# A change to a kernel

A Trainium2 kernel in raw Bass. Each change is traced through the code before it is run; then its result is given, and at the end why.

## The inputs

From the reference program:

~~~python
D_MODEL = 1024
BATCH = 1
SEQ = 512
DEPTH = 2
DEC_BATCH = 8
DEC_SEQ = 4
PAST_LEN = 4096
PAGE_SIZE = 128
D_MIX = 2 * D_MODEL
D_CONV = D_MIX // 2
D_SSD = D_MIX - D_CONV
SSD_HEAD_DIM = 64
SSD_HEADS = D_SSD // SSD_HEAD_DIM
SSD_GROUPS = 2
SSD_HEADS_PER_GROUP = SSD_HEADS // SSD_GROUPS
SSD_STATE = 128
SSD_CONV = 4
SSD_CHUNK = 128
SHORT_CONV = 3
D_XBC = D_SSD + 2 * SSD_GROUPS * SSD_STATE
D_IN_PROJ = 3 * D_CONV + D_SSD + D_XBC + SSD_HEADS
D_FF = 2816
N_EXPERTS = 8
TOP_K = 2
D_FF_EXPERT = D_FF // TOP_K
N_DENSE = (DEPTH + 1) // 2
N_MOE = DEPTH // 2
EPS = 1e-6
kernel_name = 'hymba_style_shortconv_ssd_hybrid_step'
~~~

The reference program's inputs, by name, type and shape:

~~~text
x_prompt: float32 [1, 512, 1024]
x_sample: float32 [8, 4, 1024]
c_prompt: float32 [1, 1024]
c_sample: float32 [8, 1024]
state_conva: float32 [2, 8, 2, 1024]
state_convb: float32 [2, 8, 3, 1536]
state_ssm: float32 [2, 8, 16, 64, 128]
ada_w: float32 [2, 1024, 6144]
ada_b: float32 [2, 6144]
norm_pre_mix: float32 [2, 1024]
norm_post_mix: float32 [2, 1024]
norm_pre_ffn: float32 [2, 1024]
norm_post_ffn: float32 [2, 1024]
w_in: float32 [2, 1024, 5648]
w_out: float32 [2, 2048, 1024]
conva_w: float32 [2, 3, 1024]
convb_w: float32 [2, 4, 1536]
convb_b: float32 [2, 1536]
dt_bias: float32 [2, 16]
a_log: float32 [2, 16]
d_skip: float32 [2, 16]
ssd_norm: float32 [2, 1024]
ffd_w_gate: float32 [1, 1024, 2816]
ffd_w_up: float32 [1, 1024, 2816]
ffd_w_down: float32 [1, 2816, 1024]
moe_router: float32 [1, 1024, 8]
moe_w_gate: float32 [1, 8, 1024, 1408]
moe_w_up: float32 [1, 8, 1024, 1408]
moe_w_down: float32 [1, 8, 1408, 1024]
~~~

## The kernel

This version passes the check below. Parts that the changes do not touch are left out, as marked.

~~~python
from contextlib import ExitStack
import numpy as np
import concourse.bass as bass
from concourse import mybir
ALU = mybir.AluOpType
ACT = mybir.ActivationFunctionType
F32 = mybir.dt.float32
F32R = mybir.dt.float32r
AX_X = mybir.AxisListType.X
P = 128
D = 1024
KT = D // P
# ... lines 13 to 15 left out
T = SEQ + NS
HALF = T // 2
DEPTH = 2
HEADS, HD, NST = 16, 64, 128
GROUPS = 2
GH = HEADS // GROUPS
GT = KT // GROUPS
CH = 128
NCH = SEQ // CH
XBC = 12
# ... lines 26 to 49 left out
PACK, NPACK = columns(("ada_b", MODS), ("pre_mix", KT), ("post_mix", KT), ("pre_ffn", KT), ("post_ffn", KT),
                      ("conva", 3 * KT), ("convb", 4 * XBC), ("convb_b", XBC), ("ssd_norm", KT), ("d_skip", KT),
# ... lines 52 to 84 left out
class Tally:
    def __init__(self, sem, engine):
        self.sem, self.engine, self.base, self.n = sem, engine, 0, 0
    def step(self, ins):
        ins.then_inc(self.sem, 1)
        self.n += 1
    def settle(self):
        self.engine.wait_ge(self.sem, self.base + self.n)
    def enter(self, i, each):
        outer = (self.base, self.n, each)
        self.base, self.n = self.base + self.n + i * each, 0
        return outer
    def leave(self, outer, times):
        base, n, each = outer
        assert self.n == each, (self.n, each)
        self.base, self.n = base, n + times * each
def hybrid_decoder(nc, xT, cT, pack, const, count, w_router, s_conva, s_convb, s_ssm, w_ada, w_xbc, w_mix, w_out, w_gu0, w_dn0, w_gu1,
# ... lines 102 to 105 left out
    cum_rows = nc.dram_tensor("cum_rows", [DEPTH, KT, GH * CH], F32).ap()
    with ExitStack() as ctx:
        def sb(name, shape, dt=F32, where=ctx):
            return where.enter_context(nc.sbuf_tensor(name, shape, dt))
        def sem(name):
            return ctx.enter_context(nc.semaphore(name))
# ... lines 112 to 134 left out
        xreg = sb("xreg", [P, KT * T])
# ... lines 136 to 147 left out
        with ExitStack() as mixer:
            ya_hi = sb("ya_hi", [P, KT, T], F32R, mixer)
            ya_lo = sb("ya_lo", [P, KT, T], F32R, mixer)
            mix = sb("mix", [P, XBC + KT, T], F32, mixer)
# ... lines 152 to 183 left out
        ps = ctx.enter_context(nc.psum_tensor("ps", [P, 8, 512], F32))
# ... lines 185 to 191 left out
        def prm(layer, name):
            a, b = PACK[name]
            return par[:, layer, a:b]
        def view(buf, at, *shape):
            v = buf[:, at:at + int(np.prod(shape))]
            if len(shape) == 2:
                v = v.rearrange("p (a b) -> p a b", a=shape[0])
            if len(shape) == 3:
                v = v.rearrange("p (a b c) -> p a b c", a=shape[0], b=shape[1])
            return v
# ... lines 202 to 205 left out
        def over(v, n):
            return v.unsqueeze(len(v.shape)).broadcast_to([*v.shape, n])
        ident, tri, ones = con("ident"), con("tri"), con("ones").to_broadcast([P, P])
        x = view(xreg, 0, KT, T)
        xs = mix[:, 0:KT, :]
        z = mix[:, XBC:XBC + KT, :]
        B0, C0 = KT, KT + GROUPS
        win_in_b = mix[:, XBC + KT - 1, 0:XBC * NB * 3]
        win_in_a = mix[:, XBC + KT - 1, XBC * NB * 3:XBC * NB * 3 + KT * NB * 2]
# ... lines 215 to 221 stand in the diff
        Bt = view(xreg, 4096, NST)
        cbm = view(xreg, 4224, CH)
        x_st = [raw[:, j // 2, SLAB + CH * (j % 2):SLAB + CH * (j % 2 + 1)] for j in range(GT)]
        B_st = raw[:, 0, SLAB + 2 * CH:SLAB + 3 * CH]
        E_s = view(tables, SUPT * 32, GH, NS)
        xdt_s = view(tables, SUPT * 32 + GH * NS, GH * HD)
        cbm_s = view(xreg, 4224, NS)
        S0 = view(wreg, 0, GROUPS, GH * HD)
        xe_s = view(wreg, 1024, GH * HD)
# ... lines 231 to 233 left out
        cumT = view(wreg, 2560, CH)
        ecum_s = view(wreg, 2688, GH)
        yo_s = view(wreg, 2816, GH * HD)
# ... lines 237 to 241 left out
        usa = view(tables, SUPT * 32 + GH * NS + GH * HD, KT, NB * (2 + TS)).rearrange("p k (b t) -> p k b t", b=NB)
# ... lines 243 to 321 left out
        act_steps, dve_steps = sem("act_steps"), sem("dve_steps")
# ... lines 323 to 325 left out
        conv_done, xbc_ready = sem("conv_done"), sem("xbc_ready")
        yahi_ready, ya_ready = sem("yahi_ready"), sem("ya_ready")
        cum_done, cum_x, cum_e = sem("cum_done"), sem("cum_x"), sem("cum_e")
        cumT_ready, cum_out, cum_in = sem("cumT_ready"), sem("cum_out"), sem("cum_in")
# ... lines 330 to 337 stand in the diff
        gz_ready, gy_ready, ybf_ready, ybhi_ready, yb_ready = (sem("gz_ready"), sem("gy_ready"), sem("ybf_ready"),
                                                               sem("ybhi_ready"), sem("yb_ready"))
        win_landed, win_packed, windows_in = sem("win_landed"), sem("win_packed"), sem("windows_in")
        windows_out, state_out, x_back, spill_out = (sem("windows_out"),
# ... lines 342 to 370 left out
        for L in range(DEPTH):
            FIRST.append({"xbc": pair, "mix": pair + N_XBC // 2, "outA": pair + (N_XBC + N_MIX) // 2,
# ... lines 373 to 378 left out
        def narrow_of(L, nth):
            return {(0, 0): (prm(0, "w_dt"), 1), (1, 0): (prm(1, "w_dt"), 2), (1, 1): (router[:, :], 3)}.get((L, nth))
# ... lines 381 to 403 left out
        def _(sp):
            sp.dma_start(cond[:, :, :].rearrange("p k b -> p (k b)"), cT).then_inc(cond_in, 16)
            sp.dma_start(xreg[:, :], xT).then_inc(x_in, 16)
# ... lines 407 to 415 left out
            for L in range(DEPTH):
# ... lines 417 to 421 left out
                with sp.Fori(0 if L else 1, N_XBC // 2) as i:
# ... lines 423 to 429 left out
                with sp.Fori(0, KT) as i:
                    mA, mB = i * 2 + first["mix"], i * 2 + (first["mix"] + 1)
# ... lines 432 to 436 left out
                    sp.dma_start(E.rearrange("p h t -> p (h t)"), cum_rows[L, i].unsqueeze(0).broadcast_to([P, GH * CH])
                                 ).then_inc(cum_in, 16)
                    load_slab(mB, 1, w_mix[L, i * 4 + 3], SLAB)
                with sp.Fori(0, KT) as i:
                    load_pair(i + first["outA"], lambda s: w_out[L, i * 2 + s], SLAB)
                def expert(u, e):
                    with sp.Fori(0, FT) as j:
                        load_pair(u * EP + j + first["exp"], lambda s: w_gu0[e, j * 2 + s], SLAB)
                    with sp.Fori(0, N_DOWN // 2) as j:
                        load_pair(u * EP + j + (FT + first["exp"]), lambda s: w_dn0[e, j * 2 + s], SLABMAX)
                if L == 0:
                    with sp.Fori(0, NEXP[0]) as e:
                        expert(e, e)
                else:
# ... lines 451 to 473 left out
                    for c in range(NCH + 1):
                        rows = CH if c < NCH else NS
                        sp.wait_ge(rows_ready, c + 1)
                        sp.dma_start(h_rows[c * CH:c * CH + rows, :], htok[0:rows, c, :]).then_inc(h_out, 16)
# ... lines 478 to 484 left out
                    def unit(u, after_wide):
                        e = sp.value_load(units[0:1, bass.ds(u + 1, 1)], min_val=0, max_val=NE - 1)
# ... lines 487 to 497 left out
                    with sp.Fori(1, wide) as u:
                        unit(u, True)
                    unit(wide, True)
                    with sp.Fori(wide + 1, n) as u:
# ... lines 502 to 505 left out
            for k in range(0, KT, 2):
                sp.wait_ge(x_ready, (DEPTH * 2 - 1) * KT + k + 2)
                sp.dma_start(yT[:, k * T:(k + 2) * T], xreg[:, k * T:(k + 2) * T]).then_inc(y_out, 16)
            sp.wait_ge(y_out, 16 * (KT // 2))
        @block.gpsimd
        def _(pool):
# ... lines 512 to 521 left out
            for g in range(GROUPS):
                for name, what, shift in (("tri_seq", "tri_seq", NS), ("same_seq", "same_seq", NS), ("in_seq", "in_seq", NB),
                                          ("of_seq", "in_seq", 0), ("tri_any", "tri_seq", 0)):
                    a, b = CONST[what]
                    to = PAIR[name][0] + g * shift
                    pool.dma_start(cst_pair[g * NS:(g + 1) * NS, to:to + b - a], const[0:NS, a:b]).then_inc(pair_in, 16)
            for L in range(DEPTH):
                if L:
                    pool.wait_ge(x_ready, 2 * KT * L)
                    pool.dma_start(x_spill, xreg[:, :]).then_inc(spill_out, 16)
# ... lines 532 to 543 left out
                ada_load(3 * L + 2, range(KT))
                pool.wait_ge(xbc_ready, XBC * (L + 1) + 1)
                with pool.Fori(0, KT) as i:
                    pool.wait_ge(chunk_pe, i + (KT * L + 1))
# ... lines 548 to 557 stand in the diff
                    for g in range(GROUPS):
                        pool.wait_ge(seq_out[g], i * 16 + (16 + 16 * NB * L))
                        pool.dma_start(S0[:, g, :], s_ssm[L, (i + 1) % NB, g]).then_inc(seq_in[g], 16)
                pool.wait_ge(ya_ready, KT * (L + 1))
                pool.wait_ge(units_free, (KT + 1) * (L + 1))
                pool.dma_start(o_sp[L], xreg[:, 2048:3072]).then_inc(state_out, 16)
# ... lines 564 to 589 left out
                def fetch_rows(value, column):
# ... lines 591 to 594 left out
                    nc.gpsimd.indirect_dma_start(xu[:, :], None, h_rows,
                                                 bass.IndirectOffsetOnAxis(ap=row_now[:, 0:1], axis=0)).then_inc(xu_in, 16)
                def fetch_over(value, column):
# ... lines 598 to 601 left out
                    nc.gpsimd.indirect_dma_start(xu2[0:OVER, :], None, h_rows,
                                                 bass.IndirectOffsetOnAxis(ap=row_now2[0:OVER, 0:1], axis=0)
                                                 ).then_inc(xu2_in, 16)
                def fetch_results(s, c):
                    rows = CH if c < NCH else NS
                    nc.gpsimd.indirect_dma_start(
                        y_got_tile(s, c)[0:rows], None, y_rows.rearrange("n p d -> (n p) d"),
                        bass.IndirectOffsetOnAxis(ap=y_row[0:rows, s, c:c + 1], axis=0)).then_inc(y_got[s][c], 16)
# ... lines 610 to 613 left out
                nc.gpsimd.indirect_dma_start(xu[:, :], None, h_rows,
                                             bass.IndirectOffsetOnAxis(ap=row_now[:, 0:1], axis=0)).then_inc(xu_in, 16)
                nc.gpsimd.tensor_copy(row_now2[:, :], row_of[:, 0:1]).then_inc(row2_copied, 1)
                pool.wait_ge(row2_copied, 1)
                nc.gpsimd.indirect_dma_start(xu2[0:OVER, :], None, h_rows,
                                             bass.IndirectOffsetOnAxis(ap=row_now2[0:OVER, 0:1], axis=0)).then_inc(xu2_in, 16)
# ... lines 620 to 624 left out
                with pool.Fori(1, wide) as u:
                    fetch_rows(u + 1, row_of[:, bass.ds(u + (NE + 1), 1)])
                    fetch_over(u + 1, row_of[:, bass.ds(u + 1, 1)])
                with pool.Fori(wide, n) as u:
                    fetch_rows(u + 1, row_of[:, bass.ds(u + (NE + 1), 1)])
# ... lines 630 to 638 left out
        def _(act):
# ... lines 640 to 653 left out
            def make_rstd(idx, n, to):
# ... lines 655 to 657 left out
                nc.scalar.activation(to, to, ACT.Exp, scale=-0.5).then_inc(rstd_ready, 1)
# ... lines 659 to 702 left out
            for L in range(DEPTH):
# ... lines 704 to 706 left out
                with act.Fori(0, KT) as k:
# ... lines 708 to 720 left out
                st.step(nc.scalar.activation(expA, prm(L, "a_log"), ACT.Exp))
                st.settle()
                nc.scalar.activation(sp_e, sp_e, ACT.Exp).then_inc(dt_e, 1)
# ... lines 724 to 726 left out
                with act.Fori(0, N_XBC // 2) as i:
                    for s in range(2):
# ... lines 729 to 734 left out
                        nc.scalar.activation(mix[:, t, :], acc, ACT.Silu).then_inc(xbc_ready, 1)
                act.wait_ge(cum_x, L + 1)
                st.step(nc.scalar.activation(dec, ps[:, 7, 64:128].rearrange("p (c h) -> p c h", c=NCH), ACT.Exp))
                st.step(nc.scalar.activation(dec_s, ps[:, 7, 160:288].rearrange("p (c h) -> p c h", h=GH), ACT.Exp))
                nc.scalar.activation(wend, wend, ACT.Exp).then_inc(cum_e, 1)
                act.wait_ge(smp_seg, L + 1)
                nc.scalar.activation(E_s[0:NGS], E_s[0:NGS], ACT.Exp).then_inc(smp_act, 1)
                nc.scalar.activation(ecum_s[0:NGS], cum[0:NGS, NCH, 0:GH], ACT.Exp).then_inc(smp_act, 1)
                with act.Fori(0, KT) as i:
                    mA, mB = i * 2 + first["mix"], i * 2 + (first["mix"] + 1)
                    used(mA, 0)
# ... lines 746 to 752 stand in the diff
                    hi(mB, 1, SLAB)
                    act.wait_ge(taken[0], mB + 2)
                    nc.scalar.copy(ya_hi[:, i, :], ya_f).then_inc(yahi_ready, 1)
                    hi(mB + 1, 0, SLAB)
                    used(mB, 1)
                    nc.scalar.copy(halves(mix[:, i + XBC, :]), bank(1)).then_inc(taken[1], 1)
# ... lines 759 to 761 left out
                with act.Fori(0, KT) as k:
                    nc.scalar.activation(mix[:, k + XBC, :], mix[:, k + XBC, :], ACT.Silu).then_inc(gz_ready, 1)
# ... lines 764 to 774 left out
                with act.Fori(0, KT) as k:
                    act.wait_ge(gy_ready, k + (KT * L + 1))
                    nc.scalar.activation(mix[:, k + XBC, :], mix[:, k, :], ACT.Square).then_inc(sq_ready, 1)
# ... lines 778 to 783 left out
                with act.Fori(0, KT // 4) as i:
                    for s in range(2):
                        for odd in range(2):
                            gated_upper(i * 2 + s, odd)
# ... lines 788 to 798 left out
                with act.Fori(0, KT // 2 - 1) as i:
# ... lines 800 to 804 left out
                with act.Fori(0, KT) as k:
# ... lines 806 to 820 left out
                if L == 0:
                    for e in range(NEXP[0]):
                        m0 = e * EP + first["exp"]
                        load_silu()
                        with act.Fori(0, FT - 1) as j:
                            gate_up(m0, j, SLAB, halves(ta), tb, bank(0), hid_hi)
                        gate_up(m0, FT - 1, SLABMAX, halves(ta), tb, bank(0), hid_hi)
                        if e < NEXP[0] - 1:
                            with act.Fori(0, N_DOWN // 2 - 1) as j:
# ... lines 830 to 843 left out
                else:
                    act.wait_ge(router_x, 1)
                    nc.scalar.activation(pr, pr, ACT.Exp).then_inc(router_e, 1)
                    for c in range(NCH + 1):
                        rows = CH if c < NCH else NS
# ... lines 849 to 948 left out
                    with act.Fori(1, wide) as u:
                        unit(u, True, True)
                    unit(wide, False, True)
                    with act.Fori(wide + 1, n) as u:
# ... lines 953 to 967 left out
                    nc.scalar.activation(ssq[:, :], ssq[:, :], ACT.Exp, scale=-0.5).then_inc(rs_ready, 1)
# ... lines 969 to 976 left out
        def _(dve):
# ... lines 978 to 986 left out
            def link(ins):
                st.step(ins)
                st.settle()
# ... lines 990 to 1065 left out
            def convolve(weights, taps, i, windows, tails, bias, before):
# ... lines 1067 to 1072 left out
                for j in range(taps):
                    w = weights[:, bass.ds(i + j * n, 1)]
# ... lines 1075 to 1101 left out
            def ada_take(M):
# ... lines 1103 to 1108 left out
                v.tensor_tensor(mod[:, L, t:t + SUPT, :], modT[:, :, 0:NM], over(prm(L, "ada_b")[:, t:t + SUPT], NM),
                                ALU.add).then_inc(ada_out, 1)
            ada_take(EARLY)
            for L in range(DEPTH):
# ... lines 1113 to 1124 left out
                bias = prm(L, "dt_bias").unsqueeze(1).broadcast_to([P, NCH, HEADS])
                st.step(v.tensor_tensor(sp_x[:, 0:NCH, :], ps[:, 5, 0:64].rearrange("p (c h) -> p c h", c=NCH), bias,
                                        ALU.add))
                for g in range(GROUPS):
                    of_g = slice(g * NS, (g + 1) * NS)
                    st.step(v.tensor_tensor(sp_x[of_g, NCH, 0:GH], ps[of_g, 5, 64:64 + GH],
                                            prm(L, "dt_bias")[of_g, g * GH:(g + 1) * GH], ALU.add))
# ... lines 1132 to 1143 left out
                st.step(v.scalar_tensor_tensor(dA[:, 0:NCH, :], dt_t[:, 0:NCH, :], -1.0,
                                               expA.unsqueeze(1).broadcast_to([P, NCH, HEADS]), ALU.mult,
# ... lines 1146 to 1155 left out
                st.step(v.tensor_tensor(dA_t[0:NGS], over(dA_one, NS),
                                        pair_con("tri_any").unsqueeze(1).broadcast_to([NGS, GH, NS]), ALU.mult))
                link(v.tensor_tensor(dA_s[0:NGS], dA_one.unsqueeze(1).broadcast_to([NGS, GROUPS * NB, GH]),
# ... lines 1159 to 1161 left out
                for part in range(2):
                    with dve.Fori(0, N_XBC // 4) as i:
                        outer = st.enter(i, 2 * 9)
                        for s in range(2):
# ... lines 1166 to 1168 left out
                            convolve(prm(L, "convb"), 4, t, usb, nbp, prm(L, "convb_b")[:, bass.ds(t, 1)],
                                     lambda: dve.wait_ge(xbc_ready, t + (XBC * L + 1)))
                            lo(m + 1, s, SLAB)
                    st.leave(outer, N_XBC // 4)
                    ada_take(3 * L + 1 + part)
                    if part == 0:
                        link(v.memset(wend, 0.0))
                        dve.wait_ge(cum_done, L + 1)
                        v.tensor_copy(cumT[0:NCH * HEADS], ps[0:NCH * HEADS, 7, 288:288 + CH]).then_inc(cumT_ready, 1)
# ... lines 1178 to 1189 left out
                v.memset(S, 0.0).then_inc(units_free, 1)
# ... lines 1191 to 1194 left out
                xT_s = ps[0:NGS, 5, :].rearrange("p (h d) -> p h d", d=HD)
                st.step(v.tensor_tensor(xdt_s[0:NGS].rearrange("p (h d) -> p h d", d=HD), xT_s,
                                        over(dt_t[0:NGS, NCH, 0:GH], HD), ALU.mult))
                st.step(v.tensor_tensor(xe_s[0:NGS].rearrange("p (h d) -> p h d", d=HD), xT_s,
                                        over(wend[0:NGS, NCH, 0:GH], HD), ALU.mult))
                st.step(v.tensor_copy(Bt_s[0:NGS], ps[0:NGS, 4, 0:NST]))
                link(v.tensor_tensor(cbm_s[0:NGS], ps[0:NGS, 4, NST:NST + NS], pair_con("tri_any"), ALU.mult))
                dve.wait_ge(smp_act, 2 * (L + 1))
                v.tensor_tensor(E_s[0:NGS], E_s[0:NGS], cbm_s[0:NGS].unsqueeze(1).broadcast_to([NGS, GH, NS]), ALU.mult
                                ).then_inc(smp_G, 1)
# ... lines 1205 to 1212 stand in the diff
                    dve.wait_ge(chunk_pe, i + (KT * L + 2))
                    now = pair_con("of_seq")[:, bass.ds(i, 1)]
                    st.step(v.tensor_scalar(Bm[0:NGS], Bt_s[0:NGS], now, None, ALU.mult))
                    st.step(v.tensor_copy(Bt, ps[:, 7, 0:NST]))
# ... lines 1217 to 1219 left out
                    st.step(v.tensor_tensor(xdt.rearrange("p (h d) -> p h d", h=GH), xT_c,
                                            over(dt_t[:, c, bass.ds(h0, GH)], HD), ALU.mult))
                    st.step(v.tensor_tensor(xe.rearrange("p (h d) -> p h d", h=GH), xT_c,
                                            over(wend[:, c, bass.ds(h0, GH)], HD), ALU.mult))
                    dve.wait_ge(chunk_act, i * 2 + (1 + 2 * KT * L))
                    link(v.tensor_tensor(E, E, over(cum[:, c, bass.ds(h0, GH)], CH), ALU.subtract))
# ... lines 1226 to 1231 stand in the diff
                    dve.wait_ge(taken[1], mA + 2)
                    convolve(prm(L, "conva"), 3, i, usa, nap, 0.0, lambda: None)
                    lo(mB, 1, SLAB)
                    used(mB, 0)
                    dve.wait_ge(conv_done, i + (XBC + 2 + (XBC + KT) * L))
                    v.tensor_tensor(halves(ya_f), bank(0), halves(acc), ALU.mult).then_inc(taken[0], 1)
                    dve.wait_ge(yahi_ready, i + (KT * L + 1))
# ... lines 1239 to 1244 stand in the diff
                        st.step(v.tensor_tensor(S0g, S0g, over(dec_s[:, i + g * NB, :], HD), ALU.mult))
                    st.settle()
                    for g in range(GROUPS):
                        v.tensor_tensor(S0[:, g, :], S0[:, g, :], ps[:, 4 + g, :], ALU.add).then_inc(seq_new, 1)
# ... lines 1249 to 1263 stand in the diff
                                ).then_inc(yo_ready, 1)
                link(v.tensor_tensor(xs[:, :, SEQ:T], xs[:, :, SEQ:T], over(prm(L, "d_skip"), NS), ALU.mult))
                link(v.tensor_tensor(xs[:, :, SEQ:T], xs[:, :, SEQ:T], yd_s, ALU.add))
                dve.wait_ge(yo_turned, L + 1)
                xs_g = xs[:, :, SEQ:T].rearrange("p (g j) t -> p g j t", g=GROUPS)
                link(v.tensor_tensor(xs_g, xs_g, ps[:, 6, 0:KT * NS].rearrange("p (j g t) -> p g j t", j=GT, g=GROUPS),
                                     ALU.add))
                with dve.Fori(0, KT) as k:
                    dve.wait_ge(gz_ready, k + (KT * L + 1))
                    v.tensor_tensor(mix[:, k, :], mix[:, k, :], mix[:, k + XBC, :], ALU.mult).then_inc(gy_ready, 1)
# ... lines 1274 to 1278 left out
                link(v.tensor_tensor(zg[:, :, 0:GT // 2], zg[:, :, 0:GT // 2], zg[:, :, GT // 2:GT], ALU.add))
# ... lines 1280 to 1283 left out
                for k in range(KT + 1):
                    if k < KT:
                        dve.wait_ge(rstd_ready, NORMS * L + GATE + 1 + k // GT)
                        if k >= 2:
                            dve.wait_ge(yb_ready, KT * L + k - 1)
                        v.scalar_tensor_tensor(yb_t[k % 2], mix[:, k, :], prm(L, "ssd_norm")[:, k:k + 1], rg[k // GT],
# ... lines 1290 to 1326 left out
                if L:
# ... lines 1328 to 1332 left out
                    for c in range(1, NCH + 1):
                        link(v.tensor_scalar(token_id[:, c:c + 1], token_id[:, 0:1], float(c * CH), None, ALU.add))
# ... lines 1335 to 1346 left out
                    other = pr.unsqueeze(2).broadcast_to([P, NCH + 1, NE, NE])
# ... lines 1348 to 1350 left out
                    link(v.tensor_tensor(cmq, cmq, before.unsqueeze(1).broadcast_to([P, NCH + 1, NE, NE]), ALU.mult))
# ... lines 1352 to 1371 left out
                    link(v.tensor_tensor(q_past, over(total, NQ), q_at.unsqueeze(1).broadcast_to([P, NE, NQ]), ALU.is_gt))
                    link(v.tensor_tensor(q_sum, q_of, q_past.unsqueeze(1).broadcast_to([P, 2, NE, NQ]), ALU.mult))
                    link(v.tensor_reduce(n_units[:, :, :], q_sum, axis=AX_X, op=ALU.add))
                    link(v.tensor_tensor(q_pre.rearrange("p w (e j) -> p w e j", e=NE),
                                         before.unsqueeze(1).broadcast_to([P, 2, NE, NE]),
                                         n_units[:, :, :].unsqueeze(2).broadcast_to([P, 2, NE, NE]), ALU.mult))
# ... lines 1378 to 1391 left out
                    def by_chunk(t):
                        return t.unsqueeze(1).broadcast_to([P, NCH + 1, NE])
# ... lines 1394 to 1407 left out
                    link(v.tensor_tensor(past, over(ten, NCOL + 1),
                                         first_of[:, :].unsqueeze(1).broadcast_to([P, 2 * (NCH + 1), NCOL + 1]), ALU.is_ge))
# ... lines 1410 to 1415 left out
                    link(v.tensor_tensor(in_place, iota.unsqueeze(1).broadcast_to([P, 2 * (NCH + 1), CAP]),
                                         over(unit_no, CAP), ALU.is_equal))
                    v.memset(row_of[:, :], 0).then_inc(row_made, 1)
                    link(v.tensor_tensor(is_past[:, :, :], ends.rearrange("p w e -> p (w e)").unsqueeze(1).broadcast_to(
# ... lines 1420 to 1448 left out
                if L == 0:
                    for e in range(NEXP[0]):
                        m0, tiles = e * EP + first["exp"], e * FT
                        with dve.Fori(0, FT - 1) as j:
# ... lines 1453 to 1463 left out
                        if e < NEXP[0] - 1:
                            with dve.Fori(0, N_DOWN // 2 - 1) as j:
# ... lines 1466 to 1471 left out
                else:
# ... lines 1473 to 1579 left out
                    with dve.Fori(1, wide) as u:
                        unit(u, True, True)
                    unit(wide, False, True)
                    with dve.Fori(wide + 1, n) as u:
                        unit(u, False, False)
                    for c in LAST_ORDER:
                        rows = CH if c < NCH else NS
# ... lines 1587 to 1590 left out
                    for c in LAST_ORDER:
                        rows = CH if c < NCH else NS
# ... lines 1593 to 1611 left out
        def _(pe):
            mm = nc.tensor.matmul
            def slab(m, s, kt, a_hi, a_lo, tile=None, beside=None):
# ... lines 1615 to 1617 left out
                for k in range(kt):
                    if tile:
                        pe.wait_ge(tile[0], tile[1] + k + 1)
                    for a in (a_hi, a_lo):
                        for half in range(2):
                            mm(ps[:, 2 * s + half, 0:HALF], whi[:, s, k * P:(k + 1) * P],
# ... lines 1624 to 1628 left out
                for k in range(kt):
                    for half in range(2):
                        ins = mm(ps[:, 2 * s + half, 0:HALF], wlo[:, s, k * P:(k + 1) * P],
                                 a_hi[:, k, half * HALF:(half + 1) * HALF], start=False, stop=(k == kt - 1))
                ins.then_inc(slabs_used, 1)
            def first_pair(m, ready, count, beside=None):
# ... lines 1635 to 1637 left out
                for k in range(KT):
                    pe.wait_ge(ready, count + k + 1)
                    for s in range(2):
                        for a in (h_hi, h_lo):
                            for half in range(2):
                                mm(ps[:, 2 * s + half, 0:HALF], whi[:, s, k * P:(k + 1) * P],
# ... lines 1644 to 1646 left out
                for s in range(2):
                    pe.wait_ge(lo_split, m * 2 + (s + 1 + PRIME))
                    for k in range(KT):
                        for half in range(2):
                            ins = mm(ps[:, 2 * s + half, 0:HALF], wlo[:, s, k * P:(k + 1) * P],
                                     h_hi[:, k, half * HALF:(half + 1) * HALF], start=False, stop=(k == KT - 1))
                    ins.then_inc(slabs_used, 1)
            def ada_pieces(M, ks):
                if M and 0 in ks:
                    pe.wait_ge(ada_out, M - 1 if M % 3 == 2 else M)
                for k in ks:
                    at, landed, value = ada_slot(M, k)
                    pe.wait_ge(landed, value)
                    for r in range(SUP):
                        ins = mm(ps[32 * r:32 * r + 32, mod_bank(M), :].rearrange("p (t c) -> p t c", t=SUPT),
# ... lines 1662 to 1664 left out
            def sums_of(L, idx, src, ks, base):
                to = sums(idx)
                for n, k in enumerate(ks):
                    pe.wait_ge(sq_ready, 5 * KT * L + base + n + 1)
                    for half in range(2):
                        ins = mm(to[:, half, :], ones, src(k)[:, half * HALF:(half + 1) * HALF], start=(n == 0),
                                 stop=(n == len(ks) - 1))
                ins.then_inc(stat_done, 1)
            def sums_of_two(L, idx, parts):
                for n, (made, value, tile) in enumerate(parts):
                    pe.wait_ge(made, value)
                    for half in range(2):
                        ins = mm(sums(idx)[:, half, :], ones, tile[:, half * HALF:(half + 1) * HALF], start=(n == 0),
                                 stop=(n == len(parts) - 1))
                ins.then_inc(stat_done, 1)
            def project(L, nth, k):
# ... lines 1681 to 1685 left out
                for m, a in enumerate((h_hi, h_lo)):
                    for half in range(2):
                        ins = mm(ps[0:n2, 4 + half, 0:HALF], nar[:, n2 * k:n2 * (k + 1)],
# ... lines 1689 to 1691 left out
            def by_token(L, nth, to):
# ... lines 1693 to 1698 left out
                for c in range(NCH):
                    mm(to[:, n * c:n * (c + 1)], nar_t[0:2 * n, c * CH:(c + 1) * CH], fold, start=True, stop=True)
                if nth:
                    return mm(to[0:NS, n * NCH:n * (NCH + 1)], nar_t[0:2 * n, SEQ:T], fold, start=True, stop=True)
                for g in range(GROUPS):
                    ins = mm(to[g * NS:(g + 1) * NS, n * NCH:n * NCH + GH], nar_t[0:2 * n, SEQ:T],
# ... lines 1705 to 1707 left out
            pe.sem_inc(chunk_pe, 1)
# ... lines 1709 to 1713 left out
            for L in range(DEPTH):
# ... lines 1715 to 1717 left out
                for i in range(N_XBC // 2):
# ... lines 1719 to 1730 left out
                    if i == 0:
                        pe.wait_ge(dA_ready, L + 1)
                        dA_p = dA[:, 0:NCH, :].rearrange("p c h -> p (c h)")
                        mm(ps[:, 7, 0:64], tri, dA_p, start=True, stop=True)
                        mm(ps[:, 7, 64:128], ones, dA_p, start=True, stop=True)
                        mm(ps[0:NGS, 7, 128:128 + GH], pair_con("tri_seq"), dA[0:NGS, NCH, 0:GH], start=True, stop=True)
                        mm(ps[0:NGS, 7, 136:136 + GH], pair_con("same_seq"), dA[0:NGS, NCH, 0:GH], start=True, stop=True)
                        mm(ps[:, 7, 160:288], con("ones")[0:NGS].to_broadcast([NGS, P]), dA_s[0:NGS].rearrange("p b h -> p (b h)"),
                           start=True, stop=True)
                        mm(ps[0:NCH * HEADS, 7, 288:288 + CH], dA_p, tri, start=True, stop=True)
                        mm(ps[0:NGS, 5, 0:GH * NS], pair_con("same_group"), dA_t[0:NGS].rearrange("p h t -> p (h t)"),
                           start=True, stop=True).then_inc(cum_done, 1)
                def sample_rows():
# ... lines 1744 to 1748 left out
                    for k in range(KT):
                        g = k // GT
                        mm(ps[g * NS:(g + 1) * NS, 5, (k % GT) * P:(k % GT + 1) * P], mix[:, k, SEQ:T], ident, start=True, stop=True)
                    for g in range(GROUPS):
                        mm(ps[g * NS:(g + 1) * NS, 4, 0:P], mix[:, B0 + g, SEQ:T], ident, start=True, stop=True)
                    for g in range(GROUPS):
                        ins = mm(ps[g * NS:(g + 1) * NS, 4, P:P + NS], mix[:, B0 + g, SEQ:T], mix[:, C0 + g, SEQ:T],
                                 start=True, stop=True)
                    ins.then_inc(smp_pe, 1)
                def sample_y():
                    pe.wait_ge(smp_G, L + 1)
                    for h in range(GH):
                        for g in range(GROUPS):
                            a, at = HD * (h % 2), (h // 2) * NS + (256 if g else 0)
# ... lines 1763 to 1769 stand in the diff
                    if first_unit:
                        sample_rows()
                    pe.wait_ge(staged, i + (KT * L + 1))
                    pe.wait_ge(units_free, i + ((KT + 1) * L + 1))
                    for j in range(GT):
                        nc.tensor.transpose(ps[:, 6, j * P:(j + 1) * P], x_st[j], ident)
                    nc.tensor.transpose(ps[:, 7, 0:NST], B_st, ident)
# ... lines 1777 to 1782 stand in the diff
                        ins = mm(ps[gg * NS:(gg + 1) * NS, 4, :], mix[:, C0 + gg, SEQ:T], S0[:, gg, :], start=True, stop=True)
                    ins.then_inc(chunk_pe, 1)
# ... lines 1785 to 1807 stand in the diff
                for j in range(GT):
                    ins = nc.tensor.transpose(ps[:, 6, j * NGS:(j + 1) * NGS], yo_s[0:NGS, j * P:(j + 1) * P],
                                              ident[0:NGS, 0:NGS])
                ins.then_inc(yo_turned, 1)
# ... lines 1812 to 1814 left out
                for g in range(GROUPS):
                    sums_of_two(L, GATE + g, ((dve_steps, ADDED[L, GATE], z[:, g * GT, :]),))
                with pe.Fori(2, KT // 2) as i:
# ... lines 1818 to 1821 left out
                with pe.Fori(1, KT // 2) as i:
# ... lines 1823 to 1830 left out
                if L == 0:
                    ada_pieces(GAP, range(KT // 2, KT))
                    for e in range(NEXP[0]):
# ... lines 1834 to 1836 left out
                        with pe.Fori(0 if e else 1, FT) as j:
# ... lines 1838 to 1841 left out
                        with pe.Fori(1, N_DOWN // 2) as j:
# ... lines 1843 to 1850 left out
                for c in range(NCH + 1):
                    rows = CH if c < NCH else NS
                    if c >= 2:
                        pe.wait_ge(rows_ready, c - 1)
                    for k in range(KT):
                        ins = nc.tensor.transpose(
                            ps[0:rows, 2 * (c % 2) + k // 4, (k % 4) * P:(k % 4 + 1) * P],
                            sq[:, k, c * CH:(c + 1) * CH] if c < NCH else smp[:, k, :], ident)
# ... lines 1859 to 1861 left out
                mm(ps[:, 7, 64:96], tri, rank_p, start=True, stop=True)
                mm(ps[0:NS, 7, 96:104], tri[0:NS, 0:NS], rank[0:NS, NCH, :], start=True, stop=True)
                mm(ps[:, 7, 128:160], ones, rank_p, start=True, stop=True)
                mm(ps[:, 7, 160:168], con("ones")[0:NS].to_broadcast([NS, P]), rank[0:NS, NCH, :], start=True, stop=True
                   ).then_inc(counted, 1)
                pe.wait_ge(row_made, 1)
                for j in range(2 * (NCH + 1)):
                    c = j % (NCH + 1)
                    rows = CH if c < NCH else NS
                    ins = mm(ps[:, 7, 256:256 + NCOL], in_place[0:rows, j, :],
# ... lines 1872 to 1894 left out
                def group(u, g):
# ... lines 1896 to 1908 left out
                    for kk in range(kn):
                        k = k0 + kk
                        for m, (a, w) in enumerate(((a_hi, w_hi), (a_hi, w_lo), (a_lo, w_hi))):
                            ins = mm(to, a[:, k, :], w[:, kk].rearrange("p s c -> p (s c)"), start=(k + m == 0),
                                     stop=(k == last and m == 2))
                    return ins
                def group_over(u, g):
# ... lines 1916 to 1926 left out
                    for kk in range(kn):
                        k = k0 + kk
                        for m, ring in enumerate((whr, wlr)):
                            w = ring_group(ring, g)[:, kk].rearrange("p s c -> p (s c)")
                            ins = mm(ps[:, over_bank(chunk), 0:ns * P], a[:, k, :], w, start=(k + m == 0),
# ... lines 1932 to 1979 left out
                with pe.Fori(1, wide) as u:
                    wide_unit(u)
                with pe.Fori(wide, n) as u:
                    unit(u)
                def turn_y(c, k):
                    rows = CH if c < NCH else NS
                    to = ps[:, (k + 1) % KT, c * CH:(c + 1) * CH] if c < NCH else ps[:, 0, k * NS:(k + 1) * NS]
# ... lines 1987 to 2018 left out
    for L in range(DEPTH):
# ... lines 2020 to 2085 left out
~~~

## The check

Each version is built for the chip and then run in the instruction-level simulator with its race detector on. The run must end, and the outputs must be finite and agree with the reference within bounds. A version can fail by a data race, a semaphore race, a deadlock, NaN or inf, wrong values, a read of memory that it has not written, or a refusal by the build. The simulator fills memory that was never written with NaN and refuses most reads of bytes that still belong to an earlier tile.

## Change 1, to the kernel above

~~~diff
--- before.py
+++ after.py
@@ -215,7 +215,8 @@
         win_out_b = view(xreg, 3072, XBC * NB * 3)
         win_out_a = view(xreg, 3072 + XBC * NB * 3, KT * NB * 2)
         E = view(xreg, 0, GH, CH)
-        Ce = view(xreg, 1024, GH, CH)
+        decay = view(xreg, 1024, GH, CH)
+        carried_y = decay.rearrange("p (j o) t -> p j o t", o=2)
         S = view(xreg, 2048, GROUPS, GH * HD)
         xdt = view(xreg, 3072, GH * HD)
         xe = view(xreg, 3584, GH * HD)
@@ -330,8 +331,8 @@
         smp_pe, smp_seg, smp_act, smp_G, smp_y = (sem("smp_pe"), sem("smp_seg"), sem("smp_act"), sem("smp_G"),
                                                   sem("smp_y"))
         yo_ready, yo_turned = sem("yo_ready"), sem("yo_turned")
-        chunk_pe, chunk_seg, chunk_act, chunk_G, chunk_Ce = (sem("chunk_pe"), sem("chunk_seg"), sem("chunk_act"),
-                                                             sem("chunk_G"), sem("chunk_Ce"))
+        chunk_pe, chunk_seg, chunk_act, chunk_G, carried_taken = (sem("chunk_pe"), sem("chunk_seg"), sem("chunk_act"),
+                                                                  sem("chunk_G"), sem("carried_taken"))
         chunk_y, seq_pe, seq_new = sem("chunk_y"), sem("seq_pe"), sem("seq_new")
         seq_in = [sem("seq_in0"), sem("seq_in1")]
         seq_out = [sem("seq_out0"), sem("seq_out1")]
@@ -548,10 +549,6 @@
                     for j in range(GT):
                         nc.gpsimd.tensor_copy(x_st[j], mix[:, (i % 2) * GT + j, bass.ds((i // 2) * CH, CH)])
                     nc.gpsimd.tensor_copy(B_st, mix[:, i % 2 + B0, bass.ds((i // 2) * CH, CH)]).then_inc(staged, 1)
-                    pool.wait_ge(smp_G, L + 1)
-                    pool.wait_ge(chunk_act, i * 2 + (1 + 2 * KT * L))
-                    nc.gpsimd.tensor_tensor(Ce, Ce, mix[:, i % 2 + C0, bass.ds((i // 2) * CH, CH)].unsqueeze(
-                        1).broadcast_to([P, GH, CH]), ALU.mult).then_inc(chunk_Ce, 1)
                     for g in range(GROUPS):
                         pool.wait_ge(seq_new, i * 2 + (g + 1 + 2 * NB * L))
                         pool.dma_start(o_ss[L, i, g], S0[:, g, :]).then_inc(seq_out[g], 16)
@@ -746,7 +743,7 @@
                     nc.scalar.copy(halves(gc_s), bank(0)).then_inc(taken[0], 1)
                     hi(mB, 0, SLAB)
                     act.wait_ge(cum_in, i * 16 + (16 + 16 * KT * L))
-                    nc.scalar.activation(Ce, E, ACT.Exp).then_inc(chunk_act, 1)
+                    nc.scalar.activation(decay, E, ACT.Exp).then_inc(chunk_act, 1)
                     act.wait_ge(chunk_seg, i + (KT * L + 1))
                     nc.scalar.activation(E, E, ACT.Exp).then_inc(chunk_act, 1)
                     used(mA, 1)
@@ -1205,8 +1202,7 @@
                 dve.wait_ge(smp_y, L + 1)
                 st.step(v.tensor_copy(yd_s[:, 0:GT, :], ps[:, 5, 0:GT * NS].rearrange("p (k t) -> p k t", k=GT)))
                 link(v.tensor_copy(yd_s[:, GT:KT, :], ps[:, 7, 256:256 + GT * NS].rearrange("p (k t) -> p k t", k=GT)))
-                with dve.Fori(0, KT) as i:
-                    outer = st.enter(i, 7 + 7 + 2 + 2 + 3)
+                def mixed(i, carried):
                     c, h0 = i // 2, (i % 2) * GH
                     mA, mB = i * 2 + first["mix"], i * 2 + (first["mix"] + 1)
                     lo(mB, 0, SLAB)
@@ -1226,6 +1222,11 @@
                     v.tensor_scalar(E, E, 0.0, None, ALU.min).then_inc(chunk_seg, 1)
                     dve.wait_ge(chunk_act, i * 2 + (2 + 2 * KT * L))
                     v.tensor_tensor(E, E, cbm.unsqueeze(1).broadcast_to([P, GH, CH]), ALU.mult).then_inc(chunk_G, 1)
+                    if carried:
+                        from_S = ps[:, 5, :].rearrange("p (j t) -> p j t", j=GT)
+                        st.step(v.tensor_tensor(carried_y[0:HD, :, 0, :], carried_y[0:HD, :, 0, :], from_S[0:HD], ALU.mult))
+                        v.tensor_tensor(carried_y[HD:P, :, 0, :], carried_y[HD:P, :, 1, :], from_S[HD:P], ALU.mult
+                                        ).then_inc(carried_taken, 1)
                     used(mA, 1)
                     dve.wait_ge(taken[0], mA + 2)
                     v.tensor_tensor(halves(ub[:, 3:3 + T]), bank(1), halves(gc_s), ALU.mult).then_inc(taken[1], 1)
@@ -1239,6 +1240,13 @@
                     v.tensor_tensor(ya_lo[:, i, :], ya_f, ya_hi[:, i, :].bitcast(F32), ALU.subtract
                                     ).then_inc(ya_ready, 1)
                     lo(mB + 1, 0, SLAB)
+                    y_c = mix[:, bass.ds((i % 2) * GT, GT), bass.ds(c * CH, CH)]
+                    if carried:
+                        dve.wait_ge(carried_taken, i - GROUPS + ((KT - GROUPS) * L + 1))
+                        for j in range(GT):
+                            y = mix[:, (i % 2) * GT + j, bass.ds(c * CH, CH)]
+                            st.step(v.scalar_tensor_tensor(y, y, prm(L, "d_skip")[:, bass.ds((i % 2) * GT + j, 1)],
+                                                           carried_y[:, j, 0, :], ALU.mult, ALU.add))
                     dve.wait_ge(seq_pe, i + (KT * L + 1))
                     for g in range(GROUPS):
                         S0g = S0[:, g, :].rearrange("p (h d) -> p h d", h=GH)
@@ -1249,15 +1257,23 @@
                     Sg = S[:, i % 2, :].rearrange("p (h d) -> p h d", h=GH)
                     link(v.tensor_tensor(Sg, Sg, over(dec[:, c, bass.ds(h0, GH)], HD), ALU.mult))
                     st.step(v.tensor_tensor(S[:, i % 2, :], S[:, i % 2, :], ps[:, 6, :], ALU.add))
-                    for j in range(GT):
-                        y = mix[:, (i % 2) * GT + j, bass.ds(c * CH, CH)]
-                        ins = v.scalar_tensor_tensor(y, y, prm(L, "d_skip")[:, bass.ds((i % 2) * GT + j, 1)],
-                                                     ps[:, 7, j * CH:(j + 1) * CH], ALU.mult, ALU.add)
-                        if j < GT - 1:
-                            st.step(ins)
+                    if carried:
+                        ins = v.tensor_tensor(y_c, y_c, ps[:, 7, :].rearrange("p (j t) -> p j t", j=GT), ALU.add)
+                    else:
+                        for j in range(GT):
+                            y = mix[:, (i % 2) * GT + j, bass.ds(c * CH, CH)]
+                            ins = v.scalar_tensor_tensor(y, y, prm(L, "d_skip")[:, bass.ds((i % 2) * GT + j, 1)],
+                                                         ps[:, 7, j * CH:(j + 1) * CH], ALU.mult, ALU.add)
+                            if j < GT - 1:
+                                st.step(ins)
                     ins.then_inc(units_free, 1)
                     lo(mB + 1, 1, SLAB)
-                st.leave(outer, KT)
+                for i in range(GROUPS):
+                    mixed(i, False)
+                with dve.Fori(GROUPS, KT) as i:
+                    outer = st.enter(i - GROUPS, 7 + 1 + 7 + 4 + 2 + 2)
+                    mixed(i, True)
+                st.leave(outer, KT - GROUPS)
                 dve.wait_ge(units_free, (KT + 1) * (L + 1))
                 v.tensor_tensor(yo_s[0:NGS].rearrange("p (h d) -> p h d", d=HD),
                                 yo_s[0:NGS].rearrange("p (h d) -> p h d", d=HD), over(ecum_s[0:NGS], HD), ALU.mult
@@ -1763,7 +1779,7 @@
                             ins = mm(ps[a:a + HD, 7 if g else 5, at:at + NS], xdt_s[g * NS:(g + 1) * NS, h * HD:(h + 1) * HD],
                                      E_s[g * NS:(g + 1) * NS, h, :], start=True, stop=True)
                     ins.then_inc(smp_y, 1)
-                def mix_unit(c, g, first_unit):
+                def mix_unit(c, g, first_unit, carried):
                     i = c * 2 + g
                     mA, mB = i * 2 + first["mix"], i * 2 + (first["mix"] + 1)
                     slab(mA, 0, KT, h_hi, h_lo)
@@ -1777,6 +1793,10 @@
                     mm(ps[:, 7, NST:2 * NST], B_st, mix[:, C0 + g, bass.ds(c * CH, CH)], start=True, stop=True)
                     if first_unit:
                         sample_y()
+                    if carried:
+                        for j in range(GT):
+                            mm(ps[:, 5, j * CH:(j + 1) * CH], S[:, g, j * P:(j + 1) * P],
+                               mix[:, C0 + g, bass.ds(c * CH, CH)], start=True, stop=True)
                     for gg in range(GROUPS):
                         pe.wait_ge(seq_in[gg], i * 16 + (16 + 16 * (NB + 1) * L))
                     for gg in range(GROUPS):
@@ -1785,23 +1805,23 @@
                     slab(mA, 1, KT, h_hi, h_lo)
                     slab(mB, 0, KT, h_hi, h_lo)
                     pe.wait_ge(chunk_G, i + (KT * L + 1))
-                    pe.wait_ge(chunk_Ce, i + (KT * L + 1))
                     for j in range(GT):
-                        for what in range(2):
-                            for odd in range(2):
-                                h, a = 2 * j + odd, HD * odd
-                                w, m = ((xdt[:, h * HD:(h + 1) * HD], E), (S[:, g, h * HD:(h + 1) * HD], Ce))[what]
-                                mm(ps[a:a + HD, 7, j * CH:(j + 1) * CH], w, m[:, h, :], start=(what == 0), stop=(what == 1))
+                        for odd in range(2):
+                            h, a = 2 * j + odd, HD * odd
+                            mm(ps[a:a + HD, 7, j * CH:(j + 1) * CH], xdt[:, h * HD:(h + 1) * HD], E[:, h, :], start=True,
+                               stop=True)
+                    if carried:
+                        pe.wait_ge(carried_taken, i - GROUPS + ((KT - GROUPS) * L + 1))
                     mm(ps[:, 6, :], Bt, xe, start=True, stop=True).then_inc(chunk_y, 1)
                     for gg in range(GROUPS):
                         ins = mm(ps[:, 4 + gg, :], Bm[gg * NS:(gg + 1) * NS], xe_s[gg * NS:(gg + 1) * NS], start=True, stop=True)
                     ins.then_inc(seq_pe, 1)
                     slab(mB, 1, KT, h_hi, h_lo)
                 for g in range(GROUPS):
-                    mix_unit(0, g, g == 0)
+                    mix_unit(0, g, g == 0, False)
                 with pe.Fori(1, NCH) as c:
                     for g in range(GROUPS):
-                        mix_unit(c, g, False)
+                        mix_unit(c, g, False, True)
                 pe.wait_ge(ya_ready, KT * (L + 1))
                 slab(first["outA"], 0, KT, ya_hi, ya_lo)
                 pe.wait_ge(yo_ready, L + 1)
~~~

### Trace

1. The hunks in order.
 - Views: `Ce` becomes `decay` (xreg 1024..2047), with `carried_y` as a `[P, 4, 2, CH]` view of it.
 - Semaphores: `chunk_Ce` goes and `carried_taken` comes.
 - Pool: the `Ce` multiply and its waits on `smp_G` and `chunk_act` go.
 - ACT: the same Exp, now into `decay`.
 - DVE: the body becomes `mixed(i, carried)`. It gains two products of `carried_y` with bank 5, four y steps from `carried_y`, and one add of bank 7. Units 0 and 1 are unrolled and the loop covers 2..7.
 - PE: four matmuls S by C go into bank 5, bank 7 loses its S half, and a wait on `carried_taken` is added.

2. Algebra. The old term is the sum over n of S[n, h·64+d]·exp(cum)[h,t]·C[n,t]. The factor exp(cum) does not depend on n, because E is a row broadcast to all partitions. It can therefore multiply the product afterwards. Matmul j puts head 2j on partitions 0..63 and head 2j+1 on 64..127. The products use `carried_y[0:HD, :, 0, :]` for even heads and `carried_y[HD:P, :, 1, :]` for odd heads, both written to slot 0. The y steps read `carried_y[:, j, 0, :]` on all partitions. Units 0 and 1 have S = 0 from the memset, so skipping the term is exact.

3. Operands. Each product has one SBUF and one PSUM input, with equal start partitions (0 or 64), and writes SBUF. That respects the one-PSUM-input rule. The output of the final y add is `mix`, with one PSUM input. Each new matmul writes 128 columns of one bank. The four use `start=True` and nothing accumulates across them. The Trainium skill's PSUM page says the flag clears bits over the bank and not data, so the earlier columns survive.

4. Tally count. Old: 7+7+2+2+3 = 21. The new steps are 7, one product (the other increments `carried_taken`), 7 for the convolution, four y steps, two for S0 and two for S. That is 23, which equals `7 + 1 + 7 + 4 + 2 + 2`. `st.enter(i - GROUPS, 23)` starts at offset 0 for i=2 and reaches 5·23 at i=7. `st.leave(outer, KT - GROUPS)` adds 6·23. The unrolled units add to `n` directly. The counts close.

5. `carried_taken`. Each layer makes 6 increments. Waits at i=2, L=0 ask for 1, at i=7 for 6, and at i=2, L=1 for 0+6+1 = 7. Both waiters, PE and DVE, see one incrementing engine. The wait covers the second product. The first is a `st.step`, and `st.settle()` or a `link` before the y read would cover it. The convolution's inner lines are partly left out, but DVE is also a strict FIFO whose `carried_taken` instruction is later. No cycle appears: the products need `chunk_pe` and `chunk_act`, both produced before PE reaches its new wait.

6. Bank 5 before the new matmuls. In unit i-1 the `seq_pe` matmuls write banks 4 and 5, and DVE reads bank 5 in the add that increments `seq_new`. PE's unit i waits `units_free` at i+(KT+1)L+1, which unit i-1's last y instruction meets. For i=2, L=0 the value is 3: the memset and units 0 and 1. That instruction follows the bank 5 read in DVE's queue. Does a later DVE completion suffice? Bank 6 is already overwritten by transposes after the same `units_free`, although its reader `S + ps[:, 6, :]` is only stepped. The Trainium skill also calls the VectorE queue strict FIFO. Closed.

7. Bank 5 after them. DVE reads it after `chunk_pe` for unit i, issued after the four matmuls on an engine where matmuls complete in order. The next writer, `ps[:, 4 + gg, :]`, is behind `pe.wait_ge(carried_taken, ...)`. Closed.

8. S. The matmuls of unit i read `S[:, g]`, last written in unit i-2. That is before `units_free` of unit i-1, with DVE settles in between. The next update follows `seq_pe` of unit i. Closed.

9. y. The four steps write `y`, then `st.settle()` after the S0 steps covers them before `y_c + ps7`. Pool's staging read of the same chunk precedes `chunk_pe`. Closed.

10. Pool removal. `seq_new` still guards the state store and `seq_out` the reload. Staging still waits `chunk_pe`. Nothing printed depended on Pool passing `smp_G`. Closed.

11. The lifetime of `decay`. Before, ACT wrote it, Pool scaled it and PE read it before `chunk_y`. Now its last reader is DVE, in the y steps, well after `chunk_y` may have fired. What holds ACT's write `activation(decay, E, ACT.Exp)` of unit i until DVE's y steps of unit i-1 are done?
 - ACT's printed waits are `used(mA, 0)`, the bank 0 copy, `hi(mB, 0)` and `cum_in`.
 - `used(mA, 0)` needs PE's slab(mA,0) of unit i. That slab needs `lo(mA, 0)`, which is unit i-1's `lo(mB + 1, 0, SLAB)`. DVE issues it just before the y steps, so it does not order them. PE's `units_free` wait comes after this slab.
 - Bank 0's earlier release, `taken[0]` on the `ya_f` product, is earlier still.

12. There remains `cum_in`, produced by SP's DMA into E. Its preceding waits are among lines left out. On printed lines E's last reader is the matmul group ending in `chunk_y`, so that is all E itself needs. `chunk_y` is incremented by PE and no printed line of DVE, ACT, Pool or PE waits on it. The E refill on SP is its natural user.

13. Example i=3 with such a wait. PE fires `chunk_y` for unit 2 after `chunk_G` and `carried_taken`, while DVE is still before its convolution. SP may refill E. DVE finishes ya and `lo(mB+1, 0)`, then starts four y steps reading `decay`. PE may run slab(mA,0) of unit 3 and ACT may overwrite `decay`. No semaphore links the two. If SP instead waits `units_free`, the y steps are covered.

14. Weighing. Arithmetic, tallies, banks and S all close. The riskiest access is DVE's late read of `carried_y` against ACT's next Exp into the same bytes. No printed line orders it, and only the unseen wait before `cum_in` could. The unused `chunk_y` suggests that wait is too early. The forecast is a data race on `decay`, with a real chance of a pass if SP waits for the whole unit.

Verdict before the run: it fails with a data race (chance of passing: 44 in 100).

### Result

The version failed with a data race.

~~~text
RaceCondition: Single-core race (core 0)
WRITE(xreg) without proper synchronization with prior op READ(xreg) which is DVE instruction #299, but this WRITE is only synchronized with DVE instructions through #298.
Prior Instruction I-4665 : DVE TensorScalarPtr out=[dt.float32@mix_set:R[DVE_tmp_4663][[10880, 128], [1, 128]]] in=[dt.float32@mix_set:R[DVE_tmp_4663][[10880, 128], [1, 128]], dt.float32@par_set:R[DVE_tmp_4670][[680, 128], [1, 1]], dt.float32@xreg_set+1024:[[4352, 128], [1, 128]]] op0=AluOpType.mult reverse0=False op1=AluOpType.add reverse1=False apply_transpose=False is_tensor_scalar_addr=False is_scalar_tensor_tensor=True is_tensor_tensor_scan=False negate_second_output=False  update:S[dve_steps]++1
Current Instruction I-1903 : ACT Activation wait:S[cum_in]>=R[Activation_tmp_1900] out=[dt.float32@xreg_set+1024:[[4352, 128], [1, 1024]]] in=[dt.float32@xreg_set:[[4352, 128], [1, 1024]], 0, 1, 0] func=ActivationFunctionType.Exp  update:S[chunk_act]++1
~~~

## Trying a fix

Step 11 found it. DVE #299, the j=0 y step reading `xreg+1024`, is `carried_y`; ACT's I-1903 rewrites those bytes as `decay`, and its `cum_in` wait covers DVE only through #298. ACT needs the previous unit's `units_free`, which DVE increments after every y step.

~~~diff
--- before.py
+++ after.py
@@ -744,4 +744,5 @@
                     hi(mB, 0, SLAB)
                     act.wait_ge(cum_in, i * 16 + (16 + 16 * KT * L))
+                    act.wait_ge(units_free, i + ((KT + 1) * L + 1))
                     nc.scalar.activation(decay, E, ACT.Exp).then_inc(chunk_act, 1)
                     act.wait_ge(chunk_seg, i + (KT * L + 1))
~~~

The count is the memset plus i units, the value PE already waits for, so every product and y step of unit i-1 precedes the Exp. DVE needs nothing from ACT's unit i to finish unit i-1, and the memset precedes its wait on `smp_act`, so no cycle appears. The tallies are unchanged. What remains is a fault that this race hid, perhaps around bank 5 or in left-out lines; a pass is likely. Chance of passing: 87 in 100.

The patched version passed the check.

The pass confirms the missing order; the patched version was not run on a chip. `units_free` cures the fault, and the whole change stays. It waits past the y steps for the S update and the bank 7 add too, so ACT's Exp no longer overlaps those. By the printed lines, a wait for `seq_new` at `i * 2 + 2 * NB * L` would also cover the y steps, from an earlier place; it was not run. "its `cum_in` wait covers DVE only through #298" reads too much: the message credits no single wait.

## Why change 1 failed

The deciding rule is the message's, and the Trainium skill's overview agrees: engines run in parallel and only semaphores order them. In the passing kernel the same ACT line was safe because PE was the last reader of `Ce`, before `chunk_y`, on which SP's left-out wait likely rests. A chip could read overwritten decay values (not run).

The trace in hindsight. The forecast was right. Step 11 decided it: it took `decay` past `chunk_y` to DVE's y steps and found that the next unit's slab needs only `lo(mB + 1, 0, SLAB)`, "just before the y steps".

The 23 steps of step 4, the `carried_taken` values 1, 6 and 7 of step 5, and the `units_free` value 3 of step 6 all recount.

Steps 12 and 13 rested on left-out lines: SP's wait was a guess. The result rules out a wait that covers the whole unit, but does not print which semaphore is used. Step 13 also named the cure's semaphore, `units_free`; the patched version waits for it on ACT, not on SP. Step 5 leaned in part on partly unseen convolution lines. The patched version leaves the products, the y steps, the bank 5 matmuls and the Pool removal as the change had them, and the simulator raised nothing on it.

To carry over. When a buffer's last read moves to another engine or to a later point, follow the next overwrite back through its waits, and check that at least one of them can pass only after the new last read and not merely after the old one.
